# A change to a kernel

A Trainium2 kernel in raw Bass. Each change is traced through the code before it is run; then its result is given, and at the end why.

## The inputs

From the reference program:

~~~python
D_MODEL = 2048
BATCH = 1
SEQ = 256
DEPTH = 1
GRID_W = 64
CTX_LEN = 256
EPS = 1e-6
N_MOD = 6
D_MIX = D_MODEL
D_FOURIER = D_MIX // 2
N_FOURIER_GROUPS = 4
FOURIER_GROUP = D_FOURIER // N_FOURIER_GROUPS
D_SSM = D_MIX - D_FOURIER
SSM_HEAD_DIM = 64
SSM_HEADS = D_SSM // SSM_HEAD_DIM
SSM_GROUPS = 2
SSM_STATE = 128
SSM_CONV = 3
SSM_CHUNK = 128
D_BC = SSM_GROUPS * SSM_STATE
D_XBC = D_SSM + 2 * D_BC
OFF_Z = D_FOURIER
OFF_XBC = OFF_Z + D_SSM
OFF_DT = OFF_XBC + D_XBC
D_IN_PROJ = OFF_DT + 2 * SSM_HEADS
PEER_HEADS = 8
PEER_TOPK = 16
PEER_N_KEYS = 128
PEER_EXPERTS = PEER_N_KEYS * PEER_N_KEYS
PEER_KEY_DIM = 128
PEER_HALF = PEER_KEY_DIM // 2
PEER_TOKEN_BLOCK = 128
kernel_name = 'fourier_ssd_peer_hybrid_dit'
~~~

The reference program's inputs, by name, type and shape:

~~~text
x: float32 [1, 256, 2048]
c: float32 [1, 2048]
ctx: float32 [1, 256, 2048]
c_ctx: float32 [2048]
w_mod: float32 [1, 2048, 12288]
b_mod: float32 [1, 12288]
g_pre_mix: float32 [1, 2048]
g_post_mix: float32 [1, 2048]
g_pre_ffn: float32 [1, 2048]
g_post_ffn: float32 [1, 2048]
w_in: float32 [1, 2048, 3616]
w_fmix: float32 [1, 4, 256, 256]
conv_w: float32 [1, 3, 1536]
conv_b: float32 [1, 1536]
dt_bias_f: float32 [1, 16]
dt_bias_b: float32 [1, 16]
a_log_f: float32 [1, 16]
a_log_b: float32 [1, 16]
d_skip_f: float32 [1, 16]
d_skip_b: float32 [1, 16]
ssm_norm_w: float32 [1, 1024]
w_out: float32 [1, 2048, 2048]
w_query: float32 [1, 2048, 1024]
sub_keys_1: float32 [1, 8, 128, 64]
sub_keys_2: float32 [1, 8, 128, 64]
expert_u: float32 [1, 16384, 2048]
expert_v: float32 [1, 16384, 2048]
~~~

## The kernel

This version passes the check below. Parts that the changes do not touch are left out, as marked.

~~~python
from contextlib import ExitStack
import concourse.bass as bass
from concourse import mybir
F32 = mybir.dt.float32
U32 = mybir.dt.uint32
ALU = mybir.AluOpType
ACT = mybir.ActivationFunctionType
AX = mybir.AxisListType
P = 128
D = 2048
KT = D // P
NQ = 512
EPS = 1e-6
HEADS, HD = 16, 64
OFF_XBC, OFF_DT = 2048, 3584
XBLK, BBLK, NBLK = 8, 10, 12
GROUPS = 4
NF = 129
PH = 8
TOPK = 16
NKEYS = 128
UNITS = 2 * PH
GR = 4
NU = 8
EARLY = 5
U_EARLY = 20
BUF = 4
PARTS = 4
HALF = D // 2
BLK = PH * TOPK
DENSE = UNITS - 2
N_DENSE = DENSE * TOPK
SLOTS = [BLK, N_DENSE - BLK]
BATCH = 4
BATCHES = P // BATCH
V_SLOTS = 4
TILES = 4
LAST_TILES = 3
# ... lines 39 to 46 stand in the diff
N_RING = 4
ROWS = [m for kind, i in ITEMS for m in {"u": [], "pair": [i, i + 1], "full": [i]}[kind]]
GAIN_AT = 200
TAILS, MORE_TAILS = 4, 8
MASKED = -1e30
LOWEST = -3.0e38
C_C, C_CTX, C_BMOD, C_GPM, C_GQM, C_GPF, C_GQF, C_CW, C_CB, C_NW = 0, 16, 32, 128, 144, 160, 176, 192, 228, 240
NCOL = 248
K_ID, K_ONE, K_TU, K_TL, K_MF, K_MB = range(6)
NCST = 6
KIB = 256
RING = ([("in", OFF_XBC + n * NQ) for n in range(3)]
        + [("in", n * NQ) for n in range(4)]
        + [("out", n * NQ) for n in range(4)]
        + [("query", n * NQ) for n in range(2)])
R_XBC, R_FZ, R_OUT, R_QUERY = 0, 3, 7, 11
CHUNKS = 8
SET_OF = [0, 1, 2, 0, 1, 2, 1, 2]
SET_USE = [SET_OF[:c + 1].count(SET_OF[c]) for c in range(CHUNKS)]
SET_FREE = [0, 0, 0, 1, 2, 3, 5, 6]
AHEAD = 4
PIECES = 4
DT_AT = AHEAD + 1
MID_QUOTA = [3, 1, 4, 9, 9, 2, 4]
LATE_QUOTA = [4, 1, 1, 4, 1, 21]
LATE = 5
ROOT_G, ROOT_Y, ROOT_X, ROOT_F = 4, 6, 7, 10
OUT_ORDER = [(0, 0), (0, 1), (1, 0), (1, 1), (2, 0), (3, 0), (2, 1), (3, 1)]
TAIL_QUOTA = [0, 1, 3, 5, 8, 8, 8, 7, 7, 7, 6, 4]
ROWS_AT = (2, 0)
SUMS_AT = {(1, 0): 6, (1, 1): 7}
H2T_AT = 4
EXP_AT = 3
KEYS_AFTER, PAIRS_AFTER = 1, 5
FIRST_KEYS_AFTER, FIRST_PAIRS_AFTER, FIRST_WEIGHTS_AFTER = 4, 9, 3
WEIGHTS_AFTER = 15
STATES = [(2, 0), (3, 0), (3, 1), (2, 1), (0, 0), (1, 1)]
def xbc_bank(b):
    return b if b < AHEAD else 6 if b == AHEAD else b % 2
def ring_count(k):
    return 16 * U_EARLY // EARLY + sum(32 if kind == "pair" else 16 for kind, _ in ITEMS[k % N_RING:k + 1:N_RING])
def build(nc, x, ctx_in, w_mod, w_in, w_fmix, w_out, w_query, k1t, k2t, expert_u, expert_v,
          cols_in, rows_in, cst_in, dft_in, iota_in, out):
    with ExitStack() as ctx:
        arena = ctx.enter_context(nc.sbuf_tensor("arena", [P, 207 * KIB], F32))
        PS = ctx.enter_context(nc.psum_tensor("PS", [P, 8, NQ], F32))
        def sem(name):
            return ctx.enter_context(nc.semaphore(name))
# ... lines 95 to 141 left out
        oh1, oh2 = [[at(160 + 4 * a + 2 * b, BATCH * P).rearrange("p (t i) -> p t i", t=BATCH) for b in range(2)] for a in range(2)]
        eT, coefT = at(180.5, 2 * P).rearrange("p (a t) -> p a t", a=2), at(181.5, P)
# ... lines 144 to 170 left out
        used = [0]
        def small(n, space=misc, dtype=F32):
            a = used[0]
            used[0] += n
            assert used[0] <= 896
# ... lines 176 to 191 left out
        iota128 = small(P)
# ... lines 193 to 205 left out
        def per_head(v, d, t):
            return dth(v)[:, d, t, :].unsqueeze(2).to_broadcast([P, HEADS, HD])
        def heads(a):
            return a.rearrange("p (h c) -> p h c", h=HEADS)
        small_in = sem("small_in")
        row_in = [sem(f"row_in{t}") for t in range(4)]
        mid_in, late_in = sem("mid_in"), sem("late_in")
        keys_in = sem("keys_in")
        ring_in = [sem(f"ring_in{s}") for s in range(2)]
        piece_in = [sem(f"piece_in{i}") for i in range(PIECES)]
        chunk_in = [sem(f"chunk_in{i}") for i in range(3)]
        tail_in = [sem(f"tail_in{s}") for s in range(MORE_TAILS)]
        act_order, dve_order, pool_order = sem("act_order"), sem("dve_order"), sem("pool_order")
        s2_ready, ssq_ready, var_ready, std_ready = sem("s2_ready"), sem("ssq_ready"), sem("var_ready"), sem("std_ready")
        xn_ready, xt_ps, ht_evac, ht_copied = sem("xn_ready"), sem("xt_ps"), sem("ht_evac"), sem("ht_copied")
        mod_ps, modrow_evac, modT_ps, ht_mod = sem("mod_ps"), sem("modrow_evac"), sem("modT_ps"), sem("ht_mod")
        mod_read = sem("mod_read")
        pads, s2pad_ready = sem("pads"), sem("s2pad_ready")
        shf_ready, betapart_ready = sem("shf_ready"), sem("betapart_ready")
        ht_shift, beta_ps, beta_ready = sem("ht_shift"), sem("beta_ps"), sem("beta_ready")
        xbc_ps, convin_evac, convmid_ready, cv_ready = sem("xbc_ps"), sem("convin_evac"), sem("convmid_ready"), sem("cv_ready")
        tr_ps, row_evac = sem("tr_ps"), sem("row_evac")
        tail_used, col_ps = sem("tail_used"), sem("col_ps")
        dt_ps, exp_in, ln_ready, adt_ready, cum_ps = sem("dt_ps"), sem("exp_in"), sem("ln_ready"), sem("adt_ready"), sem("cum_ps")
        cum_ready, dec_ready, wst_ready = sem("cum_ready"), sem("dec_ready"), sem("wst_ready")
        h_ps, h_evac, gt_ps, gt_evac = sem("h_ps"), sem("h_evac"), sem("gt_ps"), sem("gt_evac")
        decay_in = [sem(f"decay_in{d}") for d in range(2)]
        d_ready, e_ready, m_ready = sem("d_ready"), sem("e_ready"), sem("m_ready")
        w_ready, st_ps, st_used, y_ps, y_used, y_init = sem("w_ready"), sem("st_ps"), sem("st_used"), sem("y_ps"), sem("y_used"), sem("y_init")
        o_ps, o_used = sem("o_ps"), sem("o_used")
        pq_ps, pq_evac = sem("pq_ps"), sem("pq_evac")
        at_ps, at_evac, yf_ps, odd_evac, yf_evac = [sem(n) for n in (
            "at_ps", "at_evac", "yf_ps", "odd_evac", "yf_evac")]
        yg_ready, gsq_ready, yn_ready, yt_ps, yt_evac = [sem(n) for n in (
            "yg_ready", "gsq_ready", "yn_ready", "yt_ps", "yt_evac")]
        wo_ps, wo_evac = sem("wo_ps"), sem("wo_evac")
        vec_ready, rows_ps, rows_evac = sem("vec_ready"), sem("rows_ps"), sem("rows_evac")
        dram_out, grow_in = sem("dram_out"), sem("grow_in")
        x1_ready, h2_ready = [sem(n) for n in (
            "x1_ready", "h2_ready")]
        h2T_ps, h2T_evac, q_ps, q_evac, keys_zero, sc_ps, sc_evac = [sem(n) for n in (
            "h2T_ps", "h2T_evac", "q_ps", "q_evac", "keys_zero", "sc_ps", "sc_evac")]
        u_in = [sem(f"u_in{s}") for s in range(NU)]
        v_in = [sem(f"v_in{s}") for s in range(V_SLOTS)]
# ... lines 250 to 257 stand in the diff
        nmax_ready, eexp_ready, idx_ready, gate_ready = sem("nmax_ready"), sem("eexp_ready"), sem("idx_ready"), sem("gate_ready")
        u_used, v_used, coef_ready = sem("u_used"), sem("v_used"), sem("coef_ready")
        gelu_ready, coef_done, route_step = [sem(n) for n in (
            "gelu_ready", "coef_done", "route_step")]
        tailc_ready, dtpart_ready = sem("tailc_ready"), sem("dtpart_ready")
        fsq_ready, out_ready, out_done = [sem(n) for n in (
            "fsq_ready", "out_ready", "out_done")]
        block = ctx.enter_context(nc.Block())
        def chain(eng, order):
            count = [0]
            def step(ins):
                count[0] += 1
                ins.then_inc(order, 1)
                eng.wait_ge(order, count[0])
            return step
        N_SMALL = 4
        @block.sync
        def _(sp):
            wide = {"in": w_in, "out": w_out, "query": w_query}
            def ring_load(j):
                i = j - 2
                if i >= R_OUT:
                    sp.wait_ge(wo_ps, OUT_ORDER.index((i - R_OUT, 1)) + 1)
                elif i >= R_FZ:
                    sp.wait_ge(h_ps, 2 * (i - R_FZ + 1))
                elif i == R_XBC:
                    sp.wait_ge(beta_ps, 1)
                elif i > R_XBC:
                    sp.wait_ge(xbc_ps, 4 * (i - R_XBC + 1))
                elif j == R_XBC + 1:
                    sp.wait_ge(mod_ps, 4)
                name, c0 = RING[j]
                src = wide[name].rearrange("(k p) n -> p k n", p=P)[:, :, c0:c0 + NQ]
                for i in range(PIECES):
                    part = slice(i * KT // PIECES, (i + 1) * KT // PIECES)
                    sp.dma_start(wring[j % 2][:, part], src[:, part]).then_inc(ring_in[j % 2], 16)
            def first_piece(i):
                part = slice(i * KT // PIECES, (i + 1) * KT // PIECES)
                src = w_in.rearrange("(k p) n -> p k n", p=P)[:, part, OFF_XBC:OFF_XBC + NQ]
                sp.dma_start(wring[R_XBC][:, part], src).then_inc(piece_in[i], 16)
            def chunk_load(c):
# ... lines 299 to 307 left out
            for dst, src in ((cols, cols_in), (cst[:, 0:K_TU], cst_in[:, 0:K_TU]), (rowv, rows_in.to_broadcast([P, 128])), (fixed, iota_in)):
                sp.dma_start(dst, src).then_inc(small_in, 16)
# ... lines 310 to 324 left out
            def decay_load(i):
                c, d = divmod(i, 2)
                r0 = 64 * d + HEADS * c
                src = cum_dram[r0:r0 + HEADS, :].rearrange("h l -> (h l)").unsqueeze(0).to_broadcast([P, HEADS * P])
# ... lines 329 to 333 left out
            def grow_load(v):
                src = rows_dram[KT * v:KT * v + KT, :].rearrange("k p -> (k p)").unsqueeze(0).to_broadcast([P, D])
# ... lines 336 to 376 left out
            def tile_load(i):
                if i == 0:
                    sp.wait_ge(u_used, U_EARLY)
                elif i == 2:
                    sp.wait_ge(idx_ready, UNITS)
                elif i == 3:
                    sp.wait_ge(g_ps, 2 * BATCHES)
# ... lines 384 to 395 left out
            for i in range(2 * PARTS):
                t, q = divmod(i, PARTS)
                part = slice(q * D // PARTS, (q + 1) * D // PARTS)
# ... lines 399 to 402 left out
        def _(pool):
# ... lines 404 to 438 left out
            for c in range(2):
                nc.gpsimd.tensor_tensor(heads(yssm[c]), heads(xs[:, c, :]),
                                        skip[0].unsqueeze(2).to_broadcast([P, HEADS, HD]), ALU.mult).then_inc(y_init, 1)
# ... lines 442 to 472 left out
            def gather_u(n):
                if n % TOPK == 0:
                    pool.wait_ge(idx_ready, n // TOPK + 1)
                if n < U_EARLY:
                    if n == EARLY - 1:
                        pool.wait_ge(h2_ready, 2)
                    if n >= EARLY:
                        pool.wait_ge(u_used, n - EARLY + 1)
                    gather(expert_u, early[n % EARLY], early_in[n % EARLY], n)
                    return
                if n == U_EARLY:
                    pool.wait_ge(q_ps, UNITS)
                if n >= U_EARLY + NU:
                    pool.wait_ge(u_used, n - NU + 1)
                s = (n - U_EARLY) % NU
                gather(expert_u, uslot[s], u_in[s], n)
            def gather_v(m):
                if m == 0:
                    pool.wait_ge(dram_out, 80)
                if m >= V_SLOTS:
                    pool.wait_ge(v_used, m - V_SLOTS + 1)
                gather(expert_half, vslot[m % V_SLOTS], v_in[m % V_SLOTS], m, idx_left)
            def item_load(k):
                kind, i = ITEMS[k]
                slot, arrived = bring[k % N_RING], early_in[k % N_RING]
                if k == 0:
                    pool.wait_ge(sc_ps, UNITS)
                elif k in (1, 2):
                    pool.wait_ge(v_used, V_PE)
                elif k == 3:
                    pool.wait_ge(idx_ready, UNITS)
                if k >= N_RING:
                    before, j = ITEMS[k - N_RING]
                    if before == "u":
                        pool.wait_ge(u_used, j + 1)
                    else:
                        pool.wait_ge(row_added, ROWS.index(j + 1 if before == "pair" else j) + 1)
                if kind == "u" and i % TOPK == 0:
                    pool.wait_ge(idx_ready, i // TOPK + 1)
                if kind == "pair":
                    gather(expert_half, slot[:, 0:HALF], arrived, i, idx_left)
# ... lines 514 to 540 stand in the diff
                item_load(k)
        @block.scalar
        def _(act):
            step = chain(act, act_order)
            A = nc.scalar.activation
            act.wait_ge(small_in, 16 * N_SMALL)
            A(s2[:, :, 0], cols[:, C_C:C_C + KT], ACT.Silu).then_inc(s2_ready, 1)
            A(s2[:, :, 1], cols[:, C_CTX:C_CTX + KT], ACT.Silu).then_inc(s2_ready, 1)
            for t in range(4):
                act.wait_ge(row_in[t], 16)
                if t:
                    act.wait_ge(ssq_ready, t)
                A(square_out, (xrow + ctxrow)[t], ACT.Square, accum_out=ssq[:, t:t + 1]).then_inc(ssq_ready, 1)
                act.wait_ge(var_ready, t + 1)
                A(rstd[:, t:t + 1], rstd[:, t:t + 1], ACT.Sqrt).then_inc(std_ready, 1)
            def hT_out(t):
                for q in range(4):
                    act.wait_ge(xt_ps, 4 * t + q + 1)
                    A(hT[:, t // 2, 4 * q:4 * q + 4, (t % 2) * P:(t % 2 + 1) * P],
                      PS[:, 4 + q, :].rearrange("p (k t) -> p k t", k=4), ACT.Copy).then_inc(ht_evac, 1)
            def modrow_out(c):
                act.wait_ge(mod_ps, c + 1)
                if c >= 2:
                    act.wait_ge(modT_ps, c - 1)
                A(modrow[c % 2], PS[:, 4, :], ACT.Copy).then_inc(modrow_evac, 1)
            hT_out(1)
            hT_out(3)
            for c in range(CHUNKS):
                modrow_out(c)
            act.wait_ge(beta_ps, 1)
            A(betapart, PS[:, 4, :], ACT.Copy).then_inc(betapart_ready, 1)
            act.wait_ge(pads, 8)
            def conv_in(b):
                act.wait_ge(xbc_ps, b + 1)
                if b >= 2:
                    act.wait_ge(convmid_ready, b - 1)
                ns = 2 if b < BBLK else 1
                if b < AHEAD:
                    act.wait_ge(beta_ready, 1)
                    for s in range(2):
                        ins = A(convin[b % 2][:, s, 1:257], PS[:, xbc_bank(b), 256 * s:256 * s + 256], ACT.Identity, bias=beta[:, b, s:s + 1])
# ... lines 582 to 595 left out
            def rows_out(b):
                act.wait_ge(tr_ps, b + 1)
                src = PS[:, 2 + b % 2, :].rearrange("p (t c) -> p t c", t=4)
                dst = xs[:, :, b * P:(b + 1) * P] if b < XBLK else brow[:, :, b - XBLK, :]
                A(dst, src, ACT.Copy).then_inc(row_evac, 1)
# ... lines 601 to 625 left out
            def fz_out(j):
# ... lines 627 to 630 left out
                dst = (frow if j < 4 else zrow)[t][:, c * NQ:(c + 1) * NQ]
                A(dst, PS[:, j % 2, :], ACT.Copy if j < 4 else ACT.Silu).then_inc(h_evac, 1)
# ... lines 633 to 692 left out
            def wo_out(n, t):
                act.wait_ge(wo_ps, OUT_ORDER.index((n, t)) + 1)
                ps = PS[:, (n % 2) * 2 + t, :]
                dst = yrow[t][:, n * NQ:(n + 1) * NQ]
                step(A(dst, ps, ACT.Square, accum_out=ysq[:, 4 * t + n:4 * t + n + 1]))
                A(dst, ps, ACT.Copy).then_inc(wo_evac, 1)
# ... lines 699 to 721 left out
            def scores_out(u):
                act.wait_ge(sc_ps, u + 1)
# ... lines 724 to 731 left out
            for u in range(UNITS):
                t, h = divmod(u, PH)
# ... lines 734 to 743 left out
            scores_out(UNITS - 1)
            softmax_exp(1)
            def slots_out(blk):
                act.wait_ge(slots_ps, 2 * blk + 1)
                if blk:
                    act.wait_ge(oh1_ready, BATCHES)
                used = slice(0, SLOTS[blk])
                A(eT[used, 0, :], PS[used, 2, 0:P], ACT.Copy)
                A(eT[used, 1, :], PS[used, 2, P:2 * P], ACT.Copy, scale=1.0 if blk else -1.0).then_inc(slots_evac, 1)
            def coef_out(blk):
                act.wait_ge(slots_ps, 2 * blk + 2)
                A(coefT[0:SLOTS[blk], :], PS[0:SLOTS[blk], 3, 0:P], ACT.Copy).then_inc(slots_evac, 1)
            def second_halves(b):
                act.wait_ge(slots_evac, 2)
                if b >= 2:
                    act.wait_ge(g_ps, b - 1)
                o = oh2[b % 2]
                for i in range(BATCH):
                    ins = A(o[:, i, :], iota128, ACT.Abs, bias=eT[:, 1, b * BATCH + i:b * BATCH + i + 1])
                step(ins)
                step(A(o, o, ACT.Relu, scale=-1.0, bias=1.0))
                for i in range(BATCH):
                    ins = A(o[:, i, :], o[:, i, :], ACT.Copy, scale=coefT[:, b * BATCH + i:b * BATCH + i + 1])
                ins.then_inc(oh2_ready, 1)
            def g_out(b):
                blk, t = divmod(b * BATCH, P)
                act.wait_ge(g_ps, b + 1)
                A(G[blk][:, :, t:t + BATCH], PS[:, 6 + b % 2, :].rearrange("p (t i) -> p i t", t=BATCH), ACT.Copy).then_inc(g_evac, 1)
            def diagonal(m):
                if m >= DIAGS:
                    act.wait_ge(v_used, m - DIAGS + 1)
                A(diag_slot[m % DIAGS], ident, ACT.Copy, scale=coef[:, m:m + 1]).then_inc(coef_ready, 1)
            def unit(u):
                p = u % BUF
                for g in range(TOPK // GR):
                    act.wait_ge(u_used, u * TOPK + GR * (g + 1))
                    if g == 0:
                        act.wait_ge(gate_ready, u + 1)
                    A(gelu[:, p, GR * g:GR * g + GR], dots[:, p, GR * g:GR * g + GR], ACT.Gelu).then_inc(gelu_ready, 1)
                    act.wait_ge(gelu_ready, u * (TOPK // GR) + g + 1)
                    for j in range(GR * g, GR * g + GR):
                        n = u * TOPK + j
                        A(coef[:, n:n + 1], gelu[:, p, j:j + 1], ACT.Copy, scale=gate[:, p, j:j + 1]).then_inc(coef_done, 1)
                    act.wait_ge(coef_done, u * TOPK + GR * (g + 1))
                    if g == 0 and 1 <= u < UNITS - 1:
                        softmax_exp(u + 1)
                    first = u * TOPK + GR * g
                    for n in range(first, first + GR):
                        for m in V_AT.get(n + 6, []):
                            diagonal(m)
                    for n in range(first, first + GR):
                        if n == T_AT:
                            slots_out(0)
# ... lines 797 to 806 stand in the diff
            for m in V_LATE[1]:
                diagonal(m)
            for b in range(BATCHES):
                g_out(BATCHES + b)
                for m in V_LATE.get(b + 2, []) if b else []:
                    diagonal(m)
            for u in range(DENSE, UNITS):
                unit(u)
            def square(b, src, col):
                A(squares[b], src, ACT.Square, accum_out=fsq[:, col:col + 1]).then_inc(fsq_ready, 1)
            def last_root(blk):
                act.wait_ge(var_ready, ROOT_F + blk + 1)
                A(fss[:, blk:blk + 1], fss[:, blk:blk + 1], ACT.Sqrt).then_inc(std_ready, 1)
            act.wait_ge(row_added, BLK - V_PE)
            act.wait_ge(tile_used, NKEYS // 2)
            square(0, acc[0], 0)
            A(warm, ident[:, 0:1], ACT.Sqrt)
            act.wait_ge(row_added, len(ROWS))
            act.wait_ge(tile_used, NKEYS - LAST_TILES)
            square(1, acc[1][:, 0:HALF], 4)
            act.wait_ge(blk_done, 1)
            square(2, PS[:, 2:4, :].rearrange("p b n -> p (b n)"), 1)
            last_root(0)
            for h in range(2):
                act.wait_ge(right_added, h + 1)
                part = slice(HALF + h * NQ, HALF + (h + 1) * NQ)
                A(squares[3][:, h * NQ:(h + 1) * NQ], acc[1][:, part], ACT.Square, accum_out=fsq[:, 5 + h:6 + h]).then_inc(fsq_ready, 1)
            last_root(1)
        @block.vector
        def _(dve):
            step = chain(dve, dve_order)
            V = nc.vector
            tt, stt, ts = V.tensor_tensor, V.scalar_tensor_tensor, V.tensor_scalar
            step(V.memset(s2pad, 0.0))
            step(V.memset(tails[:, 2 * KT:4 * KT], 0.0))
            dve.wait_ge(s2_ready, 2)
            V.tensor_copy(s2pad[:, :, 0:2], s2).then_inc(s2pad_ready, 1)
            def normalise(t):
                r = rstd[:, t:t + 1]
                dve.wait_ge(ssq_ready, t + 1)
                ts(r, ssq[:, t:t + 1], 1.0 / D, EPS, ALU.mult, ALU.add).then_inc(var_ready, 1)
# ... lines 848 to 851 left out
                ts(xn[t % 2], (xrow + ctxrow)[t], r, None, ALU.mult).then_inc(xn_ready, 1)
# ... lines 853 to 866 left out
            def mod_columns(c):
                ks = slice(4 * (c % 4), 4 * (c % 4) + 4)
# ... lines 869 to 871 left out
                tt((modc if c < 4 else shf)[:, ks], got, cols[:, b0:b0 + 4].unsqueeze(2).to_broadcast([P, 4, 2]),
                   ALU.add).then_inc(mod_read, 1)
                dve.wait_ge(mod_read, c + 1)
            for c in range(4):
                mod_columns(c)
                ks = slice(4 * c, 4 * c + 4)
                gain = cols[:, C_GPM + 4 * c:C_GPM + 4 * c + 4].unsqueeze(2).to_broadcast([P, 4, 2])
                step(stt(scl[:, ks], modc[:, ks], 1.0, gain, ALU.add, ALU.mult))
                for k in range(4 * c, 4 * c + 4):
                    for s in range(2):
                        ts(hT[:, s, k, :], hT[:, s, k, :], scl[:, k, s:s + 1], None, ALU.mult).then_inc(ht_mod, 1)
# ... lines 883 to 885 left out
            def tail_tiles(n0, n1):
                for n in range(n0, n1):
                    half, k = divmod(n, KT)
# ... lines 889 to 895 left out
                    if k == 0:
                        if half in (2, 3):
                            dve.wait_ge(col_ps, half - 1)
                        ins = ts(acc, tile, s2[:, k, 0:1], None, ALU.mult)
# ... lines 900 to 903 left out
            def conv(b):
# ... lines 905 to 910 left out
                step(ts(mid, src[:, 0:ns, 1:257], w[1], cols[:, C_CB + b:C_CB + b + 1], ALU.mult, ALU.add))
# ... lines 912 to 915 left out
            for k in range(KT):
                for s in range(2):
                    ts(hT[:, s, k, :], hT[:, s, k, :], shf[:, k, s:s + 1], None, ALU.add).then_inc(ht_shift, 1)
# ... lines 919 to 921 left out
            for b in range(NBLK):
                conv(b)
                if b == DT_AT + 1:
                    dve.wait_ge(dt_ps, 2)
                    bias = rowv[:, 0:32].rearrange("p (d h) -> p d h", d=2).unsqueeze(2).to_broadcast([P, 2, 4, HEADS])
                    step(V.tensor_copy(dth(dt_raw), PS[:, 6, 0:128].rearrange("p (t d h) -> p d t h", t=4, d=2)))
                    for d in range(2):
                        step(tt(dth(dt_raw)[:, d], dth(dt_raw)[:, d], rowv[:, 16 * d:16 * d + 16].unsqueeze(1).to_broadcast([P, 4, HEADS]), ALU.add))
# ... lines 930 to 932 left out
                    for d in range(2):
                        ea = rowv[:, 32 + 16 * d:48 + 16 * d].unsqueeze(1).to_broadcast([P, 4, HEADS])
                        stt(dth(adt)[:, d], dth(dt)[:, d], -1.0, ea, ALU.mult, ALU.mult).then_inc(adt_ready, 1)
                if b == DT_AT + 3:
                    dve.wait_ge(cum_ready, 1)
                    ts(iota128, PS[:, 6, 256:384], -1.0, None, ALU.add)
                    tt(wst, PS[:, 6, 128:256], cum, ALU.subtract).then_inc(exp_in, 1)
                    dve.wait_ge(dec_ready, 3)
                    tt(wst, wst, dt, ALU.mult).then_inc(wst_ready, 1)
# ... lines 942 to 944 left out
            def d_make(i):
                c, d = divmod(i, 2)
                dve.wait_ge(decay_in[d], 16 * (c + 1))
                cm = dth(cum)[:, d, c, :].unsqueeze(2).to_broadcast([P, HEADS, P])
                mask = cst[:, K_MF + d, :].unsqueeze(1).to_broadcast([P, HEADS, P])
                step(tt(h3(E[d]), h3(E[d]), cm, ALU.subtract))
                stt(h3(E[d]), h3(E[d]), 0.0, mask, ALU.min, ALU.add).then_inc(d_ready, 1)
            def m_make(i):
                c, d = divmod(i, 2)
# ... lines 954 to 956 left out
                for g in range(2):
                    gt = GT[:, g, c, :].unsqueeze(1).to_broadcast([P, 8, P])
                    tt(e4[:, g], e4[:, g], gt, ALU.mult).then_inc(m_ready, 1)
# ... lines 960 to 963 left out
            def st_decay(n, new, old):
                t, d = STATES[n]
                step(tt(heads(new), heads(old), per_head(dec, d, t), ALU.mult))
            def st_update(n, new, old):
# ... lines 968 to 971 left out
                tt(n2, n2, PS[:, 6:8, :], ALU.add).then_inc(st_used, 1)
                dve.wait_ge(st_used, n + 1)
            def y_add(c):
# ... lines 975 to 977 left out
                tt(y2, y2, PS[:, 6:8, :], ALU.add).then_inc(y_used, 1)
                dve.wait_ge(y_used, c + 1)
            def o_add(i):
                c, d = divmod(i, 2)
                dve.wait_ge(o_ps, i + 1)
                tt(heads(R[:, 0:1024]), PS[:, 6:8, :].rearrange("p b (h c) -> p (b h) c", c=HD),
# ... lines 984 to 987 left out
                step(tt(yssm[c], yssm[c], R[:, 0:1024], ALU.add))
            def yf_add(g):
                dve.wait_ge(odd_evac, g + 1)
                even = PS[:, 4, 0:2 * NF].rearrange("p (b n) -> p b n", b=2)
                step(tt(catF[:, 2 * g:2 * g + 2, 0:NF], even, odd, ALU.add))
                tt(catF[:, 2 * g:2 * g + 2, 255:P:-1], even[:, :, 1:P], odd[:, :, 1:P], ALU.subtract).then_inc(yf_evac, 1)
            def y_gate(c):
                dve.wait_ge(h_evac, 8)
                tt(yssm[c], yssm[c], zrow[c], ALU.mult).then_inc(yg_ready, 1)
# ... lines 997 to 1001 left out
                ts(rs, gsq[:, 2 * c:2 * c + 2], 1.0 / NQ, EPS, ALU.mult, ALU.add).then_inc(var_ready, 1)
                dve.wait_ge(std_ready, ROOT_G + c + 1)
                step(V.reciprocal(rs, rs))
                for g in range(2):
                    yg = yssm[c][:, g * NQ:(g + 1) * NQ]
                    ts(yg, yg, rs[:, g:g + 1], None, ALU.mult).then_inc(yn_ready, 1)
            dve.wait_ge(mid_in, 32)
            dve.wait_ge(col_ps, 4)
            tt(tailc[:, 0:2, :], PS[:, 7, 256:288].rearrange("p (v k) -> p v k", v=2),
# ... lines 1011 to 1013 left out
            tt(g1, g1, cols[:, C_GQM:C_GQM + KT], ALU.mult).then_inc(vec_ready, 1)
# ... lines 1015 to 1050 left out
            def yt_out(c):
                dve.wait_ge(yt_ps, c + 1)
                nw = cols[:, C_NW:C_NW + 8].unsqueeze(2).to_broadcast([P, 8, P])
                src = PS[:, 6 - 4 * c:8 - 4 * c, :].rearrange("p b (k t) -> p (b k) t", t=P)
                tt(catS[:, :, c * P:(c + 1) * P], src, nw, ALU.mult).then_inc(yt_evac, 1)
# ... lines 1056 to 1059 left out
            step(tt(c1, PS[:, 5, 272:288], cols[:, C_BMOD + 64:C_BMOD + 80], ALU.add))
# ... lines 1061 to 1063 left out
            step(tt(gf, PS[:, 4, 16:32], cols[:, C_BMOD + 80:C_BMOD + 96], ALU.add))
            tt(gf, gf, cols[:, C_GQF:C_GQF + KT], ALU.mult).then_inc(vec_ready, 1)
            for t in range(2):
                dve.wait_ge(row_in[t], 32)
            def x1_make(t):
# ... lines 1069 to 1071 left out
                ts(r, r, 1.0 / D, EPS, ALU.mult, ALU.add).then_inc(var_ready, 1)
# ... lines 1073 to 1076 left out
                tt(xrow[t], xrow[t], yrow[t], ALU.add).then_inc(x1_ready, 1)
            def x1_variance(t):
                dve.wait_ge(ssq_ready, 4 + t + 1)
                ts(xsq[:, t:t + 1], xsq[:, t:t + 1], 1.0 / D, EPS, ALU.mult, ALU.add).then_inc(var_ready, 1)
            def h2_make(t):
# ... lines 1082 to 1087 left out
                tt(h2row[t], h2row[t], Grow[1], ALU.add).then_inc(h2_ready, 1)
# ... lines 1089 to 1099 left out
            def pick_keys(u):
                dve.wait_ge(sc_evac, u + 1 if u <= 1 else UNITS)
# ... lines 1102 to 1106 left out
                go(tt(c3, v12[:, 0, :].unsqueeze(2).to_broadcast([P, TOPK, TOPK]),
                      v12[:, 1, :].unsqueeze(1).to_broadcast([P, TOPK, TOPK]), ALU.add))
            def pick_pairs(u):
                p, top = u % 2, tops[u % 2]
                top16(top, pos, cand, cand_cut)
                ts(nmax[:, p:p + 1], top[:, 0:1], -1.0, None, ALU.mult).then_inc(nmax_ready, 1)
                go(ts(posh[:, 0, :], pos, 4, None, ALU.logical_shift_right))
                go(ts(posh[:, 1, :], pos, TOPK - 1, None, ALU.bitwise_and))
                for a in range(2):
                    go(tt(onehot, posh[:, a, :].unsqueeze(2).to_broadcast([P, TOPK, TOPK]),
                          iota16.unsqueeze(1).to_broadcast([P, TOPK, TOPK]), ALU.is_equal))
                    go(tt(onehot, onehot, i12f[:, a, :].unsqueeze(1).to_broadcast([P, TOPK, TOPK]), ALU.mult))
                    go(V.tensor_reduce(e_all[a][:, u * TOPK:(u + 1) * TOPK], onehot, AX.X, ALU.add))
                e1, e2 = [e[:, u * TOPK:(u + 1) * TOPK] for e in e_all]
                at_u = slice(u * TOPK, (u + 1) * TOPK)
                if u < DENSE:
                    go(stt(idx[:, at_u], e1, float(NKEYS), e2, ALU.mult, ALU.add))
                    ts(idx_left[:, at_u], idx[:, at_u], 1, None, ALU.logical_shift_left).then_inc(idx_ready, 1)
                else:
                    stt(idx[:, at_u], e1, float(NKEYS), e2, ALU.mult, ALU.add).then_inc(idx_ready, 1)
            def weights(u):
                p = u % 2
                dve.wait_ge(eexp_ready, u + 1)
                go(V.reciprocal(esum[:, p:p + 1], esum[:, p:p + 1]))
                ts(gate[:, u % BUF, :], eexp[p], esum[:, p:p + 1], None, ALU.mult).then_inc(gate_ready, 1)
                dve.wait_ge(gate_ready, u + 1)
            def dot(n):
                u, j = divmod(n, TOPK)
                if n < U_EARLY:
                    rows = early[n % EARLY]
                    dve.wait_ge(early_in[n % EARLY], 16 * (n // EARLY + 1))
                elif n >= N_DENSE:
                    k = ITEMS.index(("u", n))
                    rows = bring[k % N_RING]
                    dve.wait_ge(early_in[k % N_RING], ring_count(k))
                else:
                    s = (n - U_EARLY) % NU
                    rows = uslot[s]
                    dve.wait_ge(u_in[s], 16 * ((n - U_EARLY) // NU + 1))
                V.tensor_tensor_reduce(out=rows, in0=rows, in1=h2row[u // PH], scale=1.0,
                                       scalar=0.0, op0=ALU.mult, op1=ALU.add,
                                       accum_out=dots[:, u % BUF, j:j + 1]).then_inc(u_used, 1)
# ... lines 1149 to 1164 stand in the diff
                if m == V_PE:
                    dve.wait_ge(v_used, V_PE)
                    ins = stt(a, row, c, PS[:, 0:2, :].rearrange("p b n -> p (b n)"), ALU.mult, ALU.add)
                elif m == BLK:
                    dve.wait_ge(g_ps, 2 * BATCHES)
                    ins = ts(a[:, 0:HALF], row, c, None, ALU.mult)
                elif m < N_DENSE:
                    ins = stt(a[:, 0:HALF], row, c, a[:, 0:HALF], ALU.mult, ALU.add)
                elif m == N_DENSE:
                    ts(a[:, HALF:D], row[:, HALF:D], c, None, ALU.mult)
                    ins = stt(a[:, 0:HALF], row[:, 0:HALF], c, a[:, 0:HALF], ALU.mult, ALU.add)
                else:
                    ins = stt(a, row, c, a, ALU.mult, ALU.add)
                ins.then_inc(row_added, 1)
                dve.wait_ge(row_added, ROWS.index(m) + 1)
            def item(k):
                kind, i = ITEMS[k]
                if kind == "u":
                    dot(i)
                    return
                row = bring[k % N_RING]
                dve.wait_ge(coef_done, i + 2 if kind == "pair" else i + 1)
                dve.wait_ge(early_in[k % N_RING], ring_count(k))
                if kind == "full":
                    add_row(i, row)
                else:
                    add_row(i, row[:, 0:HALF])
                    add_row(i + 1, row[:, HALF:D])
            def close(blk):
                f = fss[:, blk:blk + 1]
                dve.wait_ge(fsq_ready, {0: 3, 1: 5}[blk])
                n = {0: 2, 1: 3}[blk]
                step(V.tensor_reduce(f, fsq[:, 4 * blk:4 * blk + n], AX.X, ALU.add))
                ts(f, f, 1.0 / D, EPS, ALU.mult, ALU.add).then_inc(var_ready, 1)
                if blk:
                    for h in range(2):
                        part = slice(HALF + h * NQ, HALF + (h + 1) * NQ)
                        tt(grown[1][:, part], acc[1][:, part], Grow[3][:, part], ALU.mult)
                else:
                    tt(grown[0][:, HALF:D], PS[:, 2:4, :].rearrange("p b n -> p (b n)"), Grow[3][:, HALF:D], ALU.mult)
                dve.wait_ge(std_ready, ROOT_F + blk + 1)
                step(V.reciprocal(f, f))
                for q in range(PARTS):
                    part = slice(q * D // PARTS, (q + 1) * D // PARTS)
                    src = acc[0][:, part] if blk == 0 and q < PARTS // 2 else grown[blk][:, part]
                    stt(x1row[blk][:, part], src, f, x1row[blk][:, part], ALU.mult, ALU.add).then_inc(out_ready, 1)
            pick_keys(0)
            x1_variance(1)
            pick_pairs(0)
            h2_make(1)
            for n in range(N_DENSE):
                dot(n)
                if n in weights_after:
                    weights(weights_after[n])
                if n in keys_after:
# ... lines 1220 to 1226 stand in the diff
            for k in range(len(ITEMS)):
                item(k)
                if ITEMS[k] == ("u", N_DENSE + TOPK - 1):
                    weights(UNITS - 1)
                if ITEMS[k] == ("pair", GAIN_AT):
                    dve.wait_ge(fsq_ready, 1)
                    dve.wait_ge(grow_in, 96)
                    step(tt(acc[0], acc[0], Grow[3][:, 0:HALF], ALU.mult))
            dve.wait_ge(tile_used, NKEYS - LAST_TILES)
            tt(grown[1][:, 0:HALF], acc[1][:, 0:HALF], Grow[3][:, 0:HALF], ALU.mult)
            dve.wait_ge(blk_done, 1)
            close(0)
            for h in range(2):
                part = slice(HALF + h * NQ, HALF + (h + 1) * NQ)
                dve.wait_ge(blk_done, 2 + h)
                tt(acc[1][:, part], acc[1][:, part], PS[:, 4 + h, :], ALU.add).then_inc(right_added, 1)
            dve.wait_ge(right_added, 2)
            close(1)
        @block.tensor
        def _(pe):
            M = nc.tensor.matmul
            def ring_wait(j):
                n = len([i for i in range(j % 2, j + 1, 2) if i != R_XBC])
                pe.wait_ge(ring_in[j % 2], 16 * PIECES * n)
            def row_transposes(t):
                pe.wait_ge(xn_ready, t + 1)
                for q in range(4):
                    if t >= 2:
                        pe.wait_ge(ht_copied if t == 2 else ht_evac, q + 1)
                    for i in range(4):
                        k = 4 * q + i
                        ins = nc.tensor.transpose(PS[:, 4 * (t % 2) + q, i * P:(i + 1) * P], xn[t % 2][:, k * P:(k + 1) * P], ident)
                    ins.then_inc(xt_ps, 1)
            def mod_product(c):
                g = SET_OF[c]
                pe.wait_ge(chunk_in[g], 16 * PIECES * SET_USE[c])
                pe.wait_ge(modrow_evac, c) if c else pe.wait_ge(ht_evac, 8)
                for i in range(4):
                    for j in range(4):
                        ins = M(PS[32 * j:32 * j + 32, 4, :], s2pad[:, 4 * i + j, :], chunk_set[g][i][:, j, :],
                                start=(i == 0), stop=(i == 3), tile_position=(0, 32 * j))
# ... lines 1268 to 1289 left out
            def xbc(b):
# ... lines 1291 to 1297 left out
                dst = PS[:, xbc_bank(b), 0:256 * ns]
                for k in range(KT):
# ... lines 1300 to 1302 left out
                    o = dst.rearrange("p (s t) -> p s t", s=2) if ns == 2 else dst
# ... lines 1304 to 1385 left out
            def half_chunk(j):
                c, t = divmod(j, 2)
# ... lines 1388 to 1414 left out
            def y_state(i):
                c, d = divmod(i, 2)
# ... lines 1417 to 1549 left out
            def query(u):
                t, h = divmod(u, PH)
# ... lines 1552 to 1561 left out
            def key_scores(u):
                t, h = divmod(u, PH)
# ... lines 1564 to 1568 left out
                M(PS[:, 6 + u % 2, 0:256], qT[:, h, t * P:(t + 1) * P], keys[:, h, :], start=True, stop=True).then_inc(sc_ps, 1)
            h2_transposes(0)
            for u in range(UNITS):
# ... lines 1572 to 1578 left out
            key_scores(UNITS - 1)
# ... lines 1580 to 1585 left out
            def slot_transposes(blk):
                pe.wait_ge(idx_ready, (PH, DENSE)[blk])
                if blk:
                    pe.wait_ge(slots_evac, 2)
                part = slice(blk * BLK, blk * BLK + SLOTS[blk])
                nc.tensor.transpose(PS[0:SLOTS[blk], 2, 0:P], e_all[0][:, part], ident)
                nc.tensor.transpose(PS[0:SLOTS[blk], 2, P:2 * P], e_all[1][:, part], ident).then_inc(slots_ps, 1)
            def coef_transpose(blk):
                pe.wait_ge(coef_done, blk * BLK + SLOTS[blk])
                nc.tensor.transpose(PS[0:SLOTS[blk], 3, 0:P], coef[:, blk * BLK:blk * BLK + SLOTS[blk]], ident).then_inc(slots_ps, 1)
            def scatter(b):
                pe.wait_ge(oh1_ready, b + 1)
                pe.wait_ge(oh2_ready, b + 1)
                pe.wait_ge(g_evac, b - 1) if b >= 2 else pe.wait_ge(sc_evac, UNITS)
                used = slice(0, SLOTS[b // BATCHES])
                for i in range(BATCH):
                    ins = M(PS[:, 6 + b % 2, i * P:(i + 1) * P], oh1[b % 2][used, i, :], oh2[b % 2][used, i, :], start=True, stop=True)
                ins.then_inc(g_ps, 1)
            def all_experts(i, blk):
                for h in range(2):
                    ins = M(PS[:, 2 + 2 * blk + h, :], G[blk][:, i, :], tile[i % TILES][:, h * NQ:(h + 1) * NQ], start=(i == 0), stop=(i == NKEYS - 1))
                    if i == NKEYS - 1 and blk + h:
                        ins.then_inc(blk_done, 1)
                return ins
            for n in range(N_DENSE):
                if n == T_AT:
                    slot_transposes(0)
                    coef_transpose(0)
                if n == T_MORE:
# ... lines 1615 to 1617 left out
                if n in G_AT:
                    scatter(G_AT[n])
            coef_transpose(1)
            for b in range(BATCHES):
                scatter(BATCHES + b)
                for m in V_LATE.get(b, []):
                    expert_rows(m)
            pe.wait_ge(g_evac, 2 * BATCHES)
# ... lines 1626 to 1629 left out
            for blk in range(2):
                for i in range(NKEYS - LAST_TILES, NKEYS):
                    pe.wait_ge(tile_in[i % TILES], 16 * (i // TILES + 1))
                    all_experts(i, blk)
# ... lines 1634 to 1672 left out
~~~

## The check

Each version is built for the chip and then run in the instruction-level simulator with its race detector on. The run must end, and the outputs must be finite and agree with the reference within bounds. A version can fail by a data race, a semaphore race, a deadlock, NaN or inf, wrong values, a read of memory that it has not written, or a refusal by the build. The simulator fills memory that was never written with NaN and refuses most reads of bytes that still belong to an earlier tile.

## Change 1, to the kernel above

~~~diff
--- before.py
+++ after.py
@@ -39,8 +39,8 @@
 DIAGS = 5
 V_SPREAD, V_PE = 86, 96
 V_AT = {n: [m for m in range(V_SPREAD) if 28 + 9 * m // 4 == n] for n in range(N_DENSE)}
-G_AT = {146 + 2 * b: b for b in range(BATCHES)}
-T_AT, T_MORE = 140, 214
+H_AT, G_AT = [{n + 2 * b: b for b in range(BATCHES)} for n in (146, 150)]
+T_AT, T_MORE = 140, 216
 V_LATE = {1: [86, 87, 88, 89], 5: [90], 9: [91], 13: [92], 17: [93], 21: [94], 25: [95]}
 ITEMS = [x for i in range(2 * TOPK) for x in (("u", N_DENSE + i), ("pair", V_PE + 2 * i))]
 ITEMS += [x for i in range(2 * TOPK) for x in (("pair", V_PE + 4 * TOPK + 2 * i), ("full", N_DENSE + i))]
@@ -250,8 +250,8 @@
         blk_done = sem("blk_done")
         right_added = sem("right_added")
         tile_in = [sem(f"tile_in{s}") for s in range(TILES)]
-        slots_ps, slots_evac, oh1_ready, oh2_ready = [sem(n) for n in (
-            "slots_ps", "slots_evac", "oh1_ready", "oh2_ready")]
+        slots_ps, slots_evac, oh1_ready, oh2_raw, oh2_ready = [sem(n) for n in (
+            "slots_ps", "slots_evac", "oh1_ready", "oh2_raw", "oh2_ready")]
         g_ps, g_evac, tile_used, row_added = [sem(n) for n in (
             "g_ps", "g_evac", "tile_used", "row_added")]
         early_in = [sem(f"early_in{s}") for s in range(EARLY)]
@@ -514,27 +514,23 @@
                     gather(expert_half, slot[:, HALF:D], arrived, i + 1, idx_left)
                 else:
                     gather(expert_u if kind == "u" else expert_v, slot, arrived, i)
-            def first_halves(b):
-                blk, t = divmod(b * BATCH, P)
-                pool.wait_ge(slots_evac, {0: 1, 1: 3}[blk])
-                if b == 0:
-                    pool.wait_ge(sc_ps, UNITS)
-                if b >= 2:
-                    pool.wait_ge(g_ps, b - 1)
-                used = slice(0, SLOTS[blk])
-                for i in range(BATCH):
-                    ins = nc.gpsimd.tensor_scalar(oh1[b % 2][used, i, :], iota128[used], eT[used, 0, t + i:t + i + 1], None, ALU.is_equal)
-                ins.then_inc(oh1_ready, 1)
+            def weigh_halves(b):
+                t = b * BATCH - P
+                used = slice(0, SLOTS[1])
+                if b == BATCHES:
+                    pool.wait_ge(slots_evac, 4)
+                pool.wait_ge(oh2_raw, b - BATCHES + 1)
+                nc.gpsimd.tensor_tensor(oh2[b % 2][used], oh2[b % 2][used],
+                                        coefT[used, t:t + BATCH].unsqueeze(2).to_broadcast([SLOTS[1], BATCH, P]),
+                                        ALU.mult).then_inc(oh2_ready, 1)
             pool.wait_ge(col_ps, 8)
             for n in range(N_DENSE):
                 gather_u(n)
                 for m in V_AT[n]:
                     gather_v(m)
-                if n in G_AT:
-                    first_halves(G_AT[n])
             item_load(0)
             for b in range(BATCHES):
-                first_halves(BATCHES + b)
+                weigh_halves(BATCHES + b)
                 for m in V_LATE.get(b, []):
                     gather_v(m)
             for k in range(1, len(ITEMS)):
@@ -797,10 +793,10 @@
                             coef_out(0)
                         if n == T_MORE:
                             slots_out(1)
-                        if n + 4 in G_AT:
-                            second_halves(G_AT[n + 4])
                         if n in G_AT:
                             g_out(G_AT[n])
+                        if n in H_AT:
+                            second_halves(H_AT[n])
             for u in range(DENSE):
                 unit(u)
             coef_out(1)
@@ -1149,16 +1145,20 @@
             keys_after = {FIRST_KEYS_AFTER: 1} | {TOPK * (r - 1) + KEYS_AFTER: r for r in range(2, UNITS)}
             pairs_after = {FIRST_PAIRS_AFTER: 1} | {TOPK * (r - 1) + PAIRS_AFTER: r for r in range(2, UNITS)}
             weights_after = {FIRST_WEIGHTS_AFTER: 0} | {TOPK * (r - 1) + WEIGHTS_AFTER: r for r in range(1, UNITS)}
+            def one_hot(dst, a, b):
+                blk, t = divmod(b * BATCH, P)
+                n = SLOTS[blk]
+                return tt(dst[b % 2][0:n], iota128[0:n].unsqueeze(1).to_broadcast([n, BATCH, P]),
+                          eT[0:n, a, t:t + BATCH].unsqueeze(2).to_broadcast([n, BATCH, P]), ALU.is_equal)
+            def first_halves(b):
+                dve.wait_ge(slots_evac, 1 if b < BATCHES else 3)
+                if b == 0:
+                    dve.wait_ge(sc_ps, UNITS)
+                if b >= 2:
+                    dve.wait_ge(g_ps, b - 1)
+                one_hot(oh1, 0, b).then_inc(oh1_ready, 1)
             def second_halves(b):
-                t = b * BATCH - P
-                used = slice(0, SLOTS[1])
-                if b == BATCHES:
-                    dve.wait_ge(slots_evac, 4)
-                dve.wait_ge(g_ps, b - 1)
-                for i in range(BATCH):
-                    ins = ts(oh2[b % 2][used, i, :], iota128[used], eT[used, 1, t + i:t + i + 1], coefT[used, t + i:t + i + 1],
-                             ALU.is_equal, ALU.mult)
-                ins.then_inc(oh2_ready, 1)
+                one_hot(oh2, 1, b).then_inc(oh2_raw, 1)
             def add_row(m, row):
                 a = acc[m // BLK]
                 c = coef[:, m:m + 1]
@@ -1220,7 +1220,10 @@
                     pick_keys(keys_after[n])
                 if n in pairs_after:
                     pick_pairs(pairs_after[n])
+                if n in G_AT:
+                    first_halves(G_AT[n])
             for b in range(BATCHES, 2 * BATCHES):
+                first_halves(b)
                 second_halves(b)
             pick_keys(UNITS - 1)
             pick_pairs(UNITS - 1)
~~~

### Trace

1. The diff, hunk by hunk.
 - Constants: `H_AT` is 146+2b and `G_AT` is 150+2b for b = 0..31 (212 for b = 31). `T_MORE` is 216.
 - Semaphores: `oh2_raw` is added.
 - Pool: `first_halves` goes, with its waits on `slots_evac`, `sc_ps` and `g_ps`. `weigh_halves` multiplies `oh2` by `coefT` for block 1 and raises `oh2_ready`.
 - ACT: `g_out` now precedes `second_halves`, which is keyed by `H_AT`.
 - DVE: `one_hot` and `first_halves` are added, writing `oh1`. `second_halves` writes an unweighted `oh2` and raises `oh2_raw`.
 - DVE loops: `first_halves` runs at `G_AT` in the dense loop, then before each `second_halves` for b = 32..63.

2. Operand shapes. For b = 0, blk, t = 0, 0 and n = 128. For b = 32, blk, t = 1, 0 and n = 96 (`SLOTS[1]` = 224−128). For b = 63, t = 124, so columns 124..127 are the last four. Output is [n, 4, 128]; `iota128` broadcasts over 4 and `eT[0:n, a, t:t+4]` over 128. All are F32 SBUF from partition 0, so the two-quadrant hazard that the Trainium skill's VectorE page describes does not arise. The Pool multiply has all operands in SBUF, as GpSimd requires. Its `t = b * BATCH - P` gives 0 at b = 32 and 124 at b = 63.

3. Values. Is any compared index negated? `slots_out(0)` uses scale −1.0 for `eT[:, 1]` and +1 for `eT[:, 0]`. DVE compares row 0 in block 0, and rows 0 and 1 in block 1, where scale is 1.0. ACT's Abs with the negated bias still serves block 0 only. Block 1 gets is_equal on DVE and the coefficient on Pool, the same product as before. `scatter` reads only `[used]`, 96 rows, all written.

4. First writers and readers. `iota128` is written on DVE before any of this, followed by cross-engine waits such as `dec_ready`; DVE's old `second_halves` read it too. `eT` block 0 comes from `slots_out(0)` and DVE waits `slots_evac` 1. Block 1 comes from `slots_out(1)`, the third increment, and `first_halves(32)` waits 3. `second_halves` dropped its wait on 4: does it need it? It reads only `eT`, which value 3 covers. `coefT` is read by Pool after `slots_evac` 4, which is `coef_out(1)`. The increments come from ACT alone, in the order 1, 2, 3, 4.

5. Overwrites of `eT` and `oh1`. `slots_out(1)` waits `oh1_ready` 32, now DVE's increment for b = 31 at n = 212, so every block 0 read of `eT[:, 0]` is over. Row 1 in block 0 is read by ACT itself, last at n = 208, with `step` after it. For `oh1[b%2]`, `first_halves(b)` waits `g_ps` b−1, which means scatter(b−2) finished: b = 2 waits 1, b = 32 waits 31, b = 63 waits 62. The first write keeps the `sc_ps` wait, moved from Pool to DVE.

6. Overwrites of `oh2`. DVE's `second_halves(32)` lacks its own `g_ps` wait. `first_halves(32)` just before it on the same queue waits 31, so scatter(30), the last reader of slot 0, is done, and ACT's write was ordered before that scatter. At b = 34, `g_ps` 33 means scatter(32) ran after `oh2_ready` 33, hence after Pool's multiply for 32. Pool starts its in-place multiply after `oh2_raw`, which rides on the DVE write itself. No unordered pair is left.

7. Can `oh2_ready` be met by the wrong increment? ACT supplies 1..32 and Pool 33..64. Pool's first comes after `slots_evac` 4, which ACT raises in `coef_out(1)`, after all its block 0 `second_halves`; ScalarE's queue is strict FIFO. So 33 cannot arrive early. `oh1_ready` has DVE alone, and `oh2_raw` has DVE alone.

8. Deadlock in the dense loop, since DVE now waits on PE. At n = 150+2b DVE needs scatter(b−2). That needs `oh1_ready` b−1, raised at DVE n−4, and ACT's `second_halves(b-2)` at ACT trip n−8. For n = 154: ACT trip 146, group 144..147, needs `u_used` 148; DVE has issued 155 dots. For n = 168 (b = 9): ACT trip 160 opens unit 10 and calls `softmax_exp(11)`, whose `pick_pairs(11)` comes at DVE n = 165, already passed. For n = 212: scatter(29) needs ACT trip 204, in unit 12. `weights(14)` at n = 223 waits for `softmax_exp(14)` in unit 13's first group, fed by `pick_pairs(14)` at n = 213.

9. ACT against PE. At trip 150 ACT runs `g_out(0)`, then `second_halves(2)`, both needing `g_ps` 1. Scatter(0) needs DVE n = 150 and ACT trip 146, both past; ACT's group 148..151 itself needs `u_used` 152, so DVE is beyond dot 150. Diagonals come six trips early and wait for `v_used` m−4, a PE position about five trips back; scatters there need ACT trips four earlier still. `scatter(b)` needs `g_out(b-2)` at ACT trip 146+2b, also behind. `expert_rows` is in left-out lines, but these printed distances match the old ones between `second_halves` and `scatter`.

10. Second block start. PE at 216 issues the second slot transposes (exact lines left out), needing `idx_ready` 14, raised at DVE n = 197. ACT's group 216..219 waits for them and for `oh1_ready` 32, raised at DVE n = 212. ACT's `g_out(31)` is at 212, so no block 0 work follows. `first_halves(32)` then finds 3.

11. Tail loop. Pool's `weigh_halves(32)` needs `oh2_raw` 1 from DVE and `slots_evac` 4, which needs only dense units and `coef_transpose(1)`. `weigh_halves(33)` follows, then `gather_v(86..89)`, the last waiting `v_used` 86, met by main-loop rows. DVE b = 34 waits scatter(32), which has both halves. PE b = 33 then consumes rows 86..89, and `gather_v(90)` at b = 5 needs `v_used` 87. No cycle appears.

12. Removed Pool waits: did later loads lean on them? Loads k ≥ 1 follow `oh2_raw` 32, which implies DVE passed `g_ps` 62. Tile 2 is released by `idx_ready` 16, which no longer implies that `coefT` was read. In the old kernel that value did not imply Pool's reads of the adjoining `eT[:, 0]` or PE's reads of `oh2` either, so those bytes were not tile 2's. Tile 3 and row `BLK` wait `g_ps` 64, which follows every Pool multiply. The arena positions of the tiles are left out.

13. Weighing. The riskiest access is DVE's overwrite of `oh2` without its own wait; `dve.wait_ge(g_ps, b - 1)` in `first_halves` closes it. The likeliest hang, DVE waiting on PE within the dots, is closed by ACT's running `second_halves(b-2)`, and `g_out(b-4)` just before it, eight trips before DVE's wait in `first_halves(b)`. No fault stands, so the forecast is a pass, with some doubt from the omitted layout lines.

Verdict before the run: it passes the check (chance of passing: 87 in 100).

### Result

The version passed the check.

## Why change 1 passed

A near version deadlocked:

~~~text
DeadlockException: Deadlock detected!
simulate(): machine quiescent with 45 timeline(s) still parked — deadlock:
  core 0 I-1696: parked on SemWait { wait: SyncWait { sync_type: semaphore, id: 246, ant_name: Some("v_used"), wait_mode: sem_ge_imm, wait_value: Some(59), wait_reg: None }, receive_overhead_ns: 8 }
  core 0 I-206: parked on SemWait { wait: SyncWait { sync_type: semaphore, id: 243, ant_name: Some("idx_ready"), wait_mode: sem_ge_imm, wait_value: Some(16), wait_reg: None }, receive_overhead_ns: 0 }
[cut]
~~~

From that version to this one:

~~~diff
--- before.py
+++ after.py
@@ -40,6 +40,6 @@
 V_SPREAD, V_PE = 86, 96
 V_AT = {n: [m for m in range(V_SPREAD) if 28 + 9 * m // 4 == n] for n in range(N_DENSE)}
-H_AT, G_AT, OUT_AT = [{n + 2 * b: b for b in range(BATCHES)} for n in (146, 152, 154)]
-T_AT, T_MORE = 140, 218
+H_AT, G_AT = [{n + 2 * b: b for b in range(BATCHES)} for n in (146, 150)]
+T_AT, T_MORE = 140, 216
 V_LATE = {1: [86, 87, 88, 89], 5: [90], 9: [91], 13: [92], 17: [93], 21: [94], 25: [95]}
 ITEMS = [x for i in range(2 * TOPK) for x in (("u", N_DENSE + i), ("pair", V_PE + 2 * i))]
@@ -794,8 +794,8 @@
                         if n == T_MORE:
                             slots_out(1)
+                        if n in G_AT:
+                            g_out(G_AT[n])
                         if n in H_AT:
                             second_halves(H_AT[n])
-                        if n in OUT_AT:
-                            g_out(OUT_AT[n])
             for u in range(DENSE):
                 unit(u)
~~~

The easiest break is ACT waiting for a product whose release lies later in ACT's own queue. `second_halves(b)` runs at trip 146+2b and waits `g_ps` b−1, which is `scatter(b-2)`. From b = 4 that scatter waits `g_evac` b−3, which is `g_out(b-4)`. With `G_AT` starting at 150, `g_out(b-4)` runs at trip 142+2b, four trips earlier. For b = 4 that is `g_out(0)` at 150 and `second_halves(4)` at 154. The line that keeps it right is `H_AT, G_AT = ... for n in (146, 150)`. The rule is the code's waits plus ScalarE's strict FIFO from the Trainium skill.

The near version put `g_out(0)` at 154 by `OUT_AT`, after `second_halves(4)` in the same trip. ACT then waits for `scatter(2)`, PE's `scatter(2)` waits for `g_out(0)`, and `g_out(0)` is queued behind ACT's wait. DVE, by its `G_AT`, likely stops in `first_halves(4)` after dot 160.

The message fits but does not name that pair. `v_used` 59 is likely Pool's `gather_v(62)` at n = 167, where 62−4+1 = 59. The printed `idx_ready` 16 wait would be a bystander. Moving `g_out` earlier removes the cycle; swapping the order alone was not run.

The trace in hindsight. The forecast was right. Step 9 decided it: "`scatter(b)` needs `g_out(b-2)` at ACT trip 146+2b, also behind" is true, four trips before the scatter's own position. It did not follow the whole chain, though: its worked trip, 150, uses `scatter(0)`, which has no `g_evac` wait. The cycle that broke the near version first appears at `second_halves(4)`. Step 13 named DVE waiting on PE as the likeliest hang, a different edge from that cycle.

No conclusion is false, but step 12 is loose: by the printed `at(180.5, 2 * P)` and `at(181.5, P)`, `coefT` adjoins `eT[:, 1]`, not `eT[:, 0]`, so its argument does not by itself keep `coefT` out of tile 2's bytes. The second slot transposes in step 10, the place of `expert_rows` in step 9 and the arena layout in step 12 rested on left-out lines. The pass settles these doubts for the simulator only; a chip run is not run.

To carry over. When a software-pipelined loop's consumer and evacuation trips are shifted, follow the slot-reuse wait through the other engine back to the same queue at the first trip where every wait is active, here b = 4, and check that the release is queued before the wait.
